# A change to a kernel

A Trainium2 kernel in raw Bass. Each change is traced through the code before it is run; then its result is given, and at the end why.

## The inputs

From the reference program:

~~~python
D_MODEL = 1024
BATCH = 1
SEQ = 1024
DEPTH = 1
CHUNK = 64
GDN_HEADS = 4
GDN_DK = 128
GDN_DV = 128
GDN_QK = GDN_HEADS * GDN_DK
GDN_VW = GDN_HEADS * GDN_DV
CONV_K = 4
FX_HEADS = 8
FX_DH = 64
FX_W = FX_HEADS * FX_DH
Q_BLOCK = 128
PEER_HEADS = 8
PEER_NKEYS = 128
PEER_DKEY = 256
PEER_TOPK = 16
PEER_NEXPERTS = PEER_NKEYS * PEER_NKEYS
PEER_TOKEN_BLOCK = 128
DEEPNORM_ALPHA = (2.0 * DEPTH) ** 0.25
DEEPNORM_BETA = (8.0 * DEPTH) ** -0.25
IN_SIZES = (GDN_QK, GDN_QK, GDN_VW, GDN_VW, GDN_HEADS, GDN_HEADS, FX_W, FX_W, FX_W, FX_HEADS, D_MODEL, D_MODEL)
IN_WIDTH = sum(IN_SIZES)
IN_VALUE_SEGMENTS = (2, 8)
kernel_name = 'hybrid_gdn_fox_peer_deepnorm'
_drawn_inputs = setup_inputs
def setup_inputs(seed: int = 0) -> dict:
    key = jax.random.key(seed)
    ks = jax.random.split(key, 20)
    f32 = jnp.float32
    L = DEPTH
    beta = DEEPNORM_BETA
    col_scale = np.ones((IN_WIDTH,), np.float32)
    off = np.cumsum((0,) + IN_SIZES)
    for seg in IN_VALUE_SEGMENTS:
        col_scale[off[seg]:off[seg + 1]] = beta
    nrm = jax.random.normal
    x = nrm(ks[0], (BATCH, SEQ, D_MODEL), f32)
    w_in = nrm(ks[1], (L, D_MODEL, IN_WIDTH), f32) * (D_MODEL ** -0.5) * jnp.asarray(col_scale)
    gdn_conv_w = nrm(ks[2], (L, CONV_K, 2 * GDN_QK + GDN_VW), f32) * (CONV_K ** -0.5)
    gdn_a_log = jnp.log(jax.random.uniform(ks[3], (L, GDN_HEADS), f32, 1.0, 16.0))
    dt = jnp.exp(jax.random.uniform(ks[4], (L, GDN_HEADS), f32, math.log(1e-3), math.log(1e-1)))
    gdn_dt_bias = dt + jnp.log(-jnp.expm1(-dt))
    gdn_norm_w = 1.0 + 0.02 * nrm(ks[5], (L, GDN_DV), f32)
    fox_f_bias = 2.0 + 0.1 * nrm(ks[6], (L, FX_HEADS), f32)
    w_out_gdn = nrm(ks[7], (L, GDN_VW, D_MODEL), f32) * (GDN_VW ** -0.5) * beta
    w_out_fox = nrm(ks[8], (L, FX_W, D_MODEL), f32) * (FX_W ** -0.5) * beta
    w_o = nrm(ks[9], (L, D_MODEL, D_MODEL), f32) * (D_MODEL ** -0.5) * beta
    ln1_g = 1.0 + 0.02 * nrm(ks[10], (L, D_MODEL), f32)
    ln1_b = 0.02 * nrm(ks[11], (L, D_MODEL), f32)
    peer_wq = nrm(ks[12], (L, D_MODEL, PEER_HEADS * PEER_DKEY), f32) * (D_MODEL ** -0.5)
    peer_keys = nrm(ks[13], (L, PEER_HEADS, 2, PEER_NKEYS, PEER_DKEY // 2), f32) * ((PEER_DKEY // 2) ** -0.5)
    peer_u = nrm(ks[14], (L, PEER_NEXPERTS, D_MODEL), f32) * (D_MODEL ** -0.5)
    peer_v = nrm(ks[15], (L, PEER_NEXPERTS, D_MODEL), f32) * beta
    ln2_g = 1.0 + 0.02 * nrm(ks[16], (L, D_MODEL), f32)
    ln2_b = 0.02 * nrm(ks[17], (L, D_MODEL), f32)
    return {'x': x, 'w_in': w_in, 'gdn_conv_w': gdn_conv_w, 'gdn_a_log': gdn_a_log, 'gdn_dt_bias': gdn_dt_bias, 'gdn_norm_w': gdn_norm_w, 'fox_f_bias': fox_f_bias, 'w_out_gdn': w_out_gdn, 'w_out_fox': w_out_fox, 'w_o': w_o, 'ln1_g': ln1_g, 'ln1_b': ln1_b, 'peer_wq': peer_wq, 'peer_keys': peer_keys, 'peer_u': peer_u, 'peer_v': peer_v, 'ln2_g': ln2_g, 'ln2_b': ln2_b}
def setup_inputs(seed=0):
    import zlib
    import numpy as np
    out = dict(_drawn_inputs(seed))
    spreads = {}
    factors = {'gdn_norm_w': 4.391, 'fox_f_bias': 35.928, 'ln2_g': 8.16, 'ln2_b': 8.214}
    for name, (base, spread) in spreads.items():
        noise = np.random.default_rng([zlib.crc32(name.encode()), seed]).standard_normal(out[name].shape)
        drawn = base * np.exp(spread * noise) if base else spread * noise
        out[name] = __import__('jax').numpy.asarray(drawn.astype(out[name].dtype))
    for name, factor in factors.items():
        out[name] = (out[name] * factor).astype(out[name].dtype)
    return out
~~~

## The kernel

This version passes the check below. Parts that the changes do not touch are left out, as marked.

~~~python
import concourse.bass as bass
from concourse import mybir
from contextlib import ExitStack
F32 = mybir.dt.float32
U32 = mybir.dt.uint32
ALU = mybir.AluOpType
ACT = mybir.ActivationFunctionType
AX = mybir.AxisListType
D = 1024
SEQ = 1024
P = 128
KB = D // P
T = 256
NB = SEQ // T
TT = T // P
NT = SEQ // P
GH = 4
FH = 8
# ... lines 19 to 24 left out
ROWS = 96
BETA0, FOX0 = 32, 64
LEVELS = 6
MA = (FH // 2) * 2 * TT
ARENA = 16070
NR = 15
LAG = 8
PROJECT = ([("sm", 0)] + [("conv", c) for c in range(13)] + [("z", 0), ("z", 1), ("rT", 0)]
           + [("fqk", c) for c in range(8)] + [("fv", 0), ("fv", 1)])
DELTA = [u for c in range(TT) for u in
         [("prod", c)] + [("lev", LEVELS * c + l) for l in range(LEVELS)] + [("wu", c), ("ws", c), ("o", c), ("og", c)]]
ATTEND = [("att", m) for m in range(MA + 1)] + [("ot", 0)]
MERGE = [("mix", i) for i in range(8)] + [("wo", i) for i in range(2 * TT)] + [("ln", tt) for tt in range(TT)]
# ... lines 38 to 44 stand in the diff
        units.append((kind, 0, i))
        upto = (n + 1) * len(beside) // len(DELTA)
        units += [(k, 0, j) for k, j in beside[done:upto]]
        done = upto
    units += [(kind, 0, i) for kind, i in ATTEND[-1:] + MERGE]
    for b in range(NB):
        if b:
            units += [(kind, b, i) for kind, i in DELTA + ATTEND + MERGE]
        after = PROJECT if b + 1 < NB else []
        done = 0
        for n, (kind, i) in enumerate(CHOOSE):
            units.append((kind, b, i))
            upto = min(len(after), max(0, (n - 1) * len(after) // (len(CHOOSE) - 4)))
            units += [(k, b + 1, j) for k, j in after[done:upto]]
            done = max(done, upto)
        assert done == len(after)
    return units
UNITS = order()
SHARE = {"sm": 8.0, "conv": 3.5, "z": 5.0, "rT": 1.5, "fqk": 3.5, "fv": 5.0, "prod": 18.0, "lev": 5.0, "wu": 4.0,
         "ws": 3.0, "o": 4.0, "og": 8.0, "att": 4.0, "ot": 4.0, "mix": 9.0, "wo": 6.0, "ln": 9.0,
         "top": 3.5, "cand": 6.5, "sel": 6.5, "idx": 3.0}
def share(kind, b):
    return SHARE[kind] * (1.0 + 0.7 * b if kind == "att" else 1.0)
def pace():
    first = UNITS.index(("idx", 0, 0))
    last = UNITS.index(("idx", NB - 1, 0))
    total = sum(share(kind, b) for kind, b, i in UNITS[first + 1:last + 1])
    dots, toks = [0], [0]
    ready, run, lately = 0, 0.0, 0
    for n, (kind, b, i) in enumerate(UNITS):
        if kind == "sel":
# ... lines 76 to 80 left out
        else:
            run += share(kind, b)
# ... lines 83 to 97 left out
    fetch = []
    for n in range(NT):
        stored = UNITS.index(("sel", n // TT, 0)) + 1
        late = next(s for s in range(len(dots)) if dots[s] >= P * (n - 1) + 64) if n else 0
        fetch.append(max(stored, late))
    for n in range(NT):
        assert begun[n] > dotted[n] and (n == 0 or begun[n] > summed[n - 1])
        assert n < 3 or fetch[n] >= summed[n - 3] + 2
        assert fetch[n] <= next(s for s in range(len(dots)) if dots[s] > P * n)
# ... lines 107 to 117 left out
    return dots, toks, dotted, begun, summed, fetch, upos, vpos
DOTS, TOKS, DOTTED, BEGUN, SUMMED, FETCH, UPOS, VPOS = pace()
U_AT, V_AT = {p: k for k, p in enumerate(UPOS)}, {p: k for k, p in enumerate(VPOS)}
PITEMS = ([("sm", 0)] + [("qkv", c) for c in range(12)] + [("z", q) for q in range(4)]
          + [("fqk", c) for c in range(8)] + [("fv", q) for q in range(4)])
def home(name, n):
    if name == "pq":
# ... lines 125 to 135 stand in the diff
    return value
LOADS = item_loads()
def build(nc, x, xT, w_qkv, w_z, w_sm, w_fqk, w_fv, w_mix, w_out, w_pq, conv_w, bias96, alog96,
          norm_w, ln, eu, ev, out):
    ctx = ExitStack()
    with ctx:
# ... lines 142 to 147 left out
        def dram(name, *shape):
            return nc.dram_tensor(name, list(shape), F32, kind="Internal").ap()
        B = [ctx.enter_context(nc.psum_tensor(f"bank{i}", [P, 512], F32)) for i in range(8)]
        BY = B[6:8]
# ... lines 152 to 159 left out
        levmask = sb("levmask", [P, LEVELS + 1, P])
# ... lines 161 to 171 left out
        wslot = sb("wslot", [P, 2, 4096])
# ... lines 173 to 175 left out
        ring = sb("ring", [P, NR, D])
# ... lines 177 to 198 left out
        oTg = r.take(GH, T)
# ... lines 200 to 207 left out
        sm = [r.take(T, rows=ROWS) for _ in range(6)]
# ... lines 209 to 221 left out
        cand = Region(r.at).take(TT, 256)
# ... lines 223 to 236 left out
        kd, kbg, vb, vn, u, wT = kn, kbT, vt, qn, Tm, Pm
        o, og, osq = DTs, kbT, vt
# ... lines 239 to 253 left out
        xTs0, Osb0, oTf0 = (ring[:, 2 * k:2 * k + n, :] for k, n in ((0, 2), (1, 1), (2, 1)))
        xTs0 = xTs0.rearrange("p a (k t) -> p (a k) t", t=T)
        Osb0 = Osb0.rearrange("p a (k t) -> p (a k) t", t=512)
        oTf0 = oTf0.rearrange("p a (k t) -> p (a k) t", t=T)
        fkst0, kh0 = ring[:, 5, 0:512], ring[:, 5, 512:1024]
        fvs0_, cB0 = ring[:, 6, :], ring[:, 7, 0:512]
        vh0, sx0 = ring[:, 7, 512:1024], ring[:, 8, 0:512]
        pT0, cBd0 = ring[:, 8, 512:768], ring[:, 8, 768:1024]
# ... lines 262 to 267 stand in the diff
        Osb, kh, vh, cB = ([a] + [v] * (NB - 1) for a, v in ((Osb0, Osb_), (kh0, kh_), (vh0, vh_), (cB0, cB_)))
        sx, pT, cBd, oTf = ([a] + [v] * (NB - 1) for a, v in ((sx0, sx_), (pT0, pT_), (cBd0, cBd_), (oTf0, oTf_)))
        PN, PF = [BY] + [B[4:6]] * (NB - 1), [BY] + [B[2:4]] * (NB - 1)
        SB = [[BY[0:1], BY[0:1]]] + [[B[0:2], B[2:4]]] * (NB - 1)
        TB = [BY[1:2]] + [B[4:6]] * (NB - 1)
# ... lines 273 to 279 left out
        sg = r.take(2, 2, T)
        mt = r.take(2, T)
# ... lines 282 to 289 left out
        g = {k: sem("g_" + k) for k in (
            "sq", "ssum", "norm", "qk", "diff", "exps", "prod", "scaled", "kbg", "x0", "t0p",
            "t0", "ms", "lp", "lpe", "lt", "lx", "wu", "wte", "ws", "vn", "o", "S",
            "osq", "ss", "rt", "og", "ogt", "oT")}
# ... lines 294 to 296 left out
        s_T, s_Te, s_O, s_Oe = sem("s_T"), sem("s_Te"), sem("s_O"), sem("s_Oe")
        s_OT, s_OTe = sem("s_OT"), sem("s_OTe")
        s_ga, s_gb2, s_sga, s_sg, s_yb, s_mix = (sems(n) for n in ("s_ga", "s_gb2", "s_sga", "s_sg", "s_yb", "s_mix"))
# ... lines 300 to 303 left out
        s_row, s_dot, s_vq = sems("s_row", NR), sem("s_dot"), sem("s_vq")
        s_gel, s_wm, s_wT, s_w32, s_yev = (sem(n) for n in ("s_gel", "s_wm", "s_wT", "s_w32", "s_yev"))
        s_yv, s_ys, s_y, s_out, s_h = sem("s_yv"), sem("s_ys"), sem("s_y"), sems("s_out", 3), sems("s_hc", 3)
        block = ctx.enter_context(nc.Block())
        def flat(v):
# ... lines 309 to 315 stand in the diff
            return PB * b + MIXED[kind] + i
        @block.sync
        def _(sp):
            for dst, src in ((cw[:, :, :], conv_w), (bias_c[:, :], bias96), (alog_c[:, :], alog96),
                             (normB[:, :], norm_w.to_broadcast([P, P]))):
                sp.dma_start(dst, src).then_inc(s_cst, 16)
            for k in range(2):
                sp.dma_start(ln2B[:, k, :], ln[2 + k:3 + k, :].to_broadcast([P, D])).then_inc(s_cst, 16)
# ... lines 324 to 330 stand in the diff
                dst = weights(name, n) if name != "sm" else weights(name, n)[:, 0:KB * ROWS]
                sp.dma_start(dst.rearrange("p (k c) -> p k c", k=src.shape[1]), src).then_inc(s_w[half][q], 16)
            def fetch_xT(b):
                sp.dma_start(xTs[b], xT[:, b * T:(b + 1) * T].rearrange("(k p) t -> p k t", p=P)).then_inc(s_xT, 16)
            def next_items(b, first, n):
                for item in range(first + 4, first + 4 + n):
                    if item < len(PITEMS):
                        fetch(*PITEMS[item])
            def sm_(b, i):
                sp.wait_ge(s_proj, projected(b, "sm", 0))
                next_items(b, 0, 1)
            def conv(b, c):
                if c < 12:
                    sp.wait_ge(s_proj, projected(b, "conv", c))
                    next_items(b, 1 + c, 1)
                if c == 3:
                    sp.wait_ge(s_rows, b + 1)
                    sp.dma_start(d_rows[:, b * T:(b + 1) * T], rows).then_inc(s_rowst, 16)
            def z(b, i):
                sp.wait_ge(s_proj, projected(b, "z", i))
                next_items(b, 13 + 2 * i, 2)
            def fqk(b, c):
                sp.wait_ge(s_proj, projected(b, "fqk", c))
                next_items(b, 17 + c, 1)
            def gates(tile):
                for dst, r0 in ((gB, 0), (bB, BETA0)):
                    for h in range(GH):
                        sp.dma_start(dst[:, h, :], d_rows[r0 + h:r0 + h + 1, tile * P:(tile + 1) * P]
                                     .to_broadcast([P, P])).then_inc(s_gb, 16)
            def rT(b, i):
                sp.wait_ge(s_rowst, 16 * (b + 1))
# ... lines 362 to 369 stand in the diff
                    sp.wait_ge(s_proj, PB * (b + 1))
                    fetch("mix", 1)
            def wu(b, c):
                if c + 1 < TT:
                    sp.wait_ge(g["wu"], TT * b + c + 1)
                    gates(TT * b + c + 1)
            def head(b, i):
                W, par = T * (b + 1), i % 2
                sp.dma_start(kh[b][:, par, 0:W], d_fk[i, :, 0:W]).then_inc(s_att[par], 16)
                sp.dma_start(vh[b][:, par, 0:W // P, :], d_fv[0:W, i * P:(i + 1) * P]
                             .rearrange("(k p) d -> p k d", p=P)).then_inc(s_att[par], 16)
            def forget(b, i, j):
                W, row = T * (b + 1), FOX0 + 2 * i + j
                sp.dma_start(cB[b][:, j, 0:W], d_rows[row:row + 1, 0:W].to_broadcast([P, W])).then_inc(s_cb[j], 16)
            def att(b, m):
                i, mm = m // 4, m % 4
                if m == 0:
                    if b:
                        sp.wait_ge(g["oT"], TT * (b + 1))
                    for j in range(2):
                        sp.wait_ge(s_fkst[j], 16 * 2 * (b + 1))
                    sp.wait_ge(s_fvst, 32 * (b + 1))
                    head(b, 0)
                    for j in range(2):
                        forget(b, 0, j)
                    if b:
                        sp.dma_start(xTm[b], xT[:, b * T:(b + 1) * T].rearrange("(k p) t -> p k t", p=P)
# ... lines 397 to 403 stand in the diff
                if mm % 2 and i + 1 < FH // 2:
                    sp.wait_ge(s_sc[1], (MA // 2) * b + m // 2 + 1)
                    forget(b, i + 1, mm // 2)
            def ot(b, i):
                sp.wait_ge(s_Oe, MA * (b + 1))
                sp.wait_ge(g["oT"], TT * (b + 1))
                sp.dma_start(h1, x[b * T:(b + 1) * T, :].rearrange("(t p) d -> p t d", p=P)).then_inc(s_xn, 16)
                for k in range(2):
                    sp.dma_start(ln1B[:, k, :], ln[k:k + 1, :].to_broadcast([P, D])).then_inc(s_xn, 16)
                if b + 1 < NB:
# ... lines 414 to 420 stand in the diff
            def wo(b, i):
                nh, tt = divmod(i, TT)
                if tt == TT - 1:
                    sp.wait_ge(s_nat, 2 * TT * b + i + 1)
                    if nh == 0:
                        for n in range(3):
                            fetch("pq", n)
                    elif b + 1 < NB:
                        for item in range(4):
                            fetch(*PITEMS[item])
            def ln_(b, tt):
                if tt == TT - 1:
                    sp.wait_ge(s_h1, TT * (b + 1))
                    sp.dma_start(d_h1[b * T:(b + 1) * T, :].rearrange("(t p) d -> p t d", p=P), h1).then_inc(s_h1st, 16)
            def scored(b, i):
                sp.wait_ge(s_scr, PH * b + i + 1)
                for n in (2 * i + 3, 2 * i + 4):
                    if n < 2 * PH:
                        fetch("pq", n)
            def top(b, n):
                if n == 0:
                    scored(b, 0)
            def sel(b, i):
                if i + 1 < PH:
                    scored(b, i + 1)
# ... lines 446 to 453 stand in the diff
            for n in range(3):
                sp.wait_ge(s_out[n], 16 * len(range(n, NT, 3)))
        @block.gpsimd
        def _(pool):
            pool.memset(ones[:, :], 1.0)
# ... lines 459 to 474 left out
            for l in range(LEVELS + 1):
# ... lines 476 to 489 left out
            def place_free(p):
                if p - NR in U_AT:
                    pool.wait_ge(s_dot, U_AT[p - NR] + 1)
                elif p - NR in V_AT:
                    pool.wait_ge(s_vq, V_AT[p - NR] // 4 + 1)
            def gather_u(k):
                n, c = divmod(k, SEL)
# ... lines 497 to 499 left out
                pool.indirect_dma_start(
                    out=ring[:, UPOS[k] % NR, :], out_offset=None, in_=eu,
# ... lines 502 to 504 left out
            def gather_v(k):
                n, i = divmod(k, P)
# ... lines 507 to 510 left out
                pool.indirect_dma_start(
                    out=ring[:, VPOS[k] % NR, :], out_offset=None, in_=ev,
# ... lines 513 to 522 left out
        def _(act):
            act.wait_ge(s_const, 1)
            act.wait_ge(s_cst, 16 * 6)
            act.activation(alog_c[:, :], alog_c[:, :], ACT.Exp).then_inc(s_cst2, 1)
            def experts(s):
                for n in range(NT):
# ... lines 529 to 536 left out
                    if s == BEGUN[n]:
                        act.wait_ge(s_wT, n + 1)
                        act.activation(wide32[:, :].rearrange("p (j r) -> p j r", j=4)[:, :, 0:1024:33],
                                       BY[0][:, 0:P].rearrange("p (j m) -> p j m", j=4), ACT.Copy).then_inc(s_w32, 1)
# ... lines 541 to 546 left out
            def sm_(b, i):
                act.wait_ge(s_smE, b + 1)
                act.activation(sm[2], sm[1], ACT.Exp, scale=-1.0)
                act.activation(sm[5], sm[0], ACT.Exp, scale=-1.0).then_inc(s_smX, 1)
                act.wait_ge(s_smU, b + 1)
                act.activation(sm[4], sm[3], ACT.Ln).then_inc(s_smL, 1)
            def conv(b, c):
# ... lines 554 to 558 left out
                if c < 12:
                    act.wait_ge(s_proj, projected(b, "conv", c))
# ... lines 561 to 565 left out
            def conv_on_pe(b, c):
                ci = 12 * (b - 1) + c
                if c < 12:
                    r = c % 2
                    act.wait_ge(s_proj, projected(b, "conv", c))
# ... lines 571 to 580 left out
                if c < 12:
                    act.wait_ge(s_cv, ci)
                    for k in range(4):
                        last = act.activation(diag[:, k, :], ident[:, :], ACT.Copy, scale=cw[:, c, k:k + 1])
# ... lines 585 to 590 left out
            def rT(b, i):
# ... lines 592 to 594 left out
            def fqk(b, c):
                i = c // 2
                act.wait_ge(s_proj, projected(b, "fqk", c))
                if c % 2 == 0:
                    act.activation(fqS[:, i, :], PF[b][0][:, 0:T], ACT.Copy, scale=FD ** -0.5).then_inc(s_fev[0], 1)
# ... lines 600 to 613 left out
            def prod(b, c):
# ... lines 615 to 619 left out
                act.activation(nr, nr, ACT.Exp, scale=-0.5).then_inc(g["norm"], 1)
                act.wait_ge(g["diff"], n + 1)
                act.activation(egB, gB, ACT.Exp)
                act.activation(DT, DT, ACT.Exp)
                act.activation(gd, gd, ACT.Exp)
                act.activation(egc, colS[:, 0:GH], ACT.Exp)
                act.activation(vt, qkvS[:, 8:12, c * P:(c + 1) * P], ACT.Copy).then_inc(g["exps"], 1)
            def lev(b, cl):
                c, l = divmod(cl, LEVELS)
                n = TT * b + c
                if l == 0:
                    act.wait_ge(g["prod"], n + 1)
                    for h in range(GH):
                        act.activation(kd[:, h, :], B[2][:, h * P:(h + 1) * P], ACT.Copy, scale=gd[:, h:h + 1])
                        last = act.activation(vb[:, h, :], B[3][:, h * P:(h + 1) * P], ACT.Copy,
                                              scale=colS[:, BETA0 + h:BETA0 + h + 1])
                    last.then_inc(g["scaled"], 1)
                    act.wait_ge(g["t0p"], n + 1)
                    act.activation(flat(Tm), B[1][:, :], ACT.Copy).then_inc(g["t0"], 1)
                act.wait_ge(g["lp"], n * LEVELS + l + 1)
                act.activation(flat(Pm), B[4][:, :], ACT.Copy).then_inc(g["lpe"], 1)
            def wu(b, c):
                act.wait_ge(g["wu"], TT * b + c + 1)
                act.activation(flat(wT), B[1][:, :], ACT.Copy).then_inc(g["wte"], 1)
            def o_(b, c):
# ... lines 645 to 648 left out
            def og_(b, c):
# ... lines 650 to 653 left out
                act.activation(oTg[:, :, c * P:(c + 1) * P],
                               B[0][:, :].rearrange("p (a b) -> p a b", a=GH), ACT.Copy).then_inc(g["oT"], 1)
            def att(b, m):
                if m < MA:
                    r, w = m % 2, (TT * b + m % TT + 1) * P
                    act.wait_ge(s_sc[r], (MA // 2) * b + m // 2 + 1)
                    act.activation(sx[b][:, r, 0:w], sx[b][:, r, 0:w], ACT.Exp, bias=nm[:, r:r + 1],
                                   accum_out=rsum[:, r:r + 1]).then_inc(s_ex[r], 1)
                if m:
                    nk = TT * b + (m - 1) % TT + 1
                    act.wait_ge(s_T, MA * b + m)
                    act.wait_ge(s_O, MA * b + m - 1)
                    for k0 in range(0, nk, 4):
                        k1 = min(nk, k0 + 4)
                        last = act.activation(flat(pT[b][:, k0:k1, :]), TB[b][k0 // 4][:, 0:(k1 - k0) * P], ACT.Copy)
                    last.then_inc(s_Te, 1)
            def ot(b, i):
                for tt in range(TT):
# ... lines 672 to 678 stand in the diff
                act.activation(sg[:, j, 0, :], B[3 * j][:, 0:T], ACT.Sigmoid).then_inc(s_sga[j], 1)
                act.wait_ge(s_gb2[j], done + 1)
                act.activation(sg[:, j, 1, :], B[3 * j + 2][:, 0:T], ACT.Sigmoid).then_inc(s_sg[j], 1)
            def ln_(b, tt):
                act.wait_ge(s_var, TT * b + tt + 1)
# ... lines 684 to 697 left out
            def top(b, n):
# ... lines 699 to 701 left out
            def cand_(b, i):
                if i + 1 < PH:
                    queries(PH * b + i + 1)
            def sel(b, i):
                it = PH * b + i
                act.wait_ge(s_gx, it + 1)
                act.activation(bv, bv, ACT.Exp).then_inc(s_gxe, 1)
                if i + 1 < PH:
                    scores(it + 1)
            def idx(b, i):
                act.wait_ge(s_iT, b + 1)
                if b >= 2:
                    act.wait_ge(s_vq, (P // 4) * TT * (b - 1))
# ... lines 715 to 721 stand in the diff
                    work[kind](b, i)
                experts(s + 1)
            for s in range(len(UNITS) + 1, len(DOTS)):
                experts(s)
        @block.vector
        def _(dve):
# ... lines 728 to 742 left out
            def moments(v, stats, mean_var):
# ... lines 744 to 748 left out
                return dve.tensor_scalar(mean_var[:, 1:2], mean_var[:, 1:2], 1e-5, None, ALU.add)
            def normed(v, gb, mean_var):
                dve.reciprocal(mean_var[:, 1:2], mean_var[:, 1:2])
# ... lines 752 to 756 left out
                return dve.tensor_tensor(v, v, gb[:, 1, :], ALU.add)
            def experts(s):
                for n in range(NT):
# ... lines 760 to 763 left out
                    if s == SUMMED[n] + 1:
                        dve.wait_ge(s_vq, (P // 4) * (n + 1))
                        for k in range(2):
                            last = dve.scalar_tensor_tensor(y[:, k * 512:(k + 1) * 512], y[:, k * 512:(k + 1) * 512],
                                                            ALPHA, BY[k][:, :], ALU.mult, ALU.add)
# ... lines 769 to 775 left out
                for k in range(DOTS[s - 1], DOTS[s]):
                    n, c = divmod(k, SEL)
# ... lines 778 to 782 left out
                    row = ring[:, p % NR, :]
                    dve.tensor_tensor_reduce(
                        out=row, in0=row, in1=h_cur[:, n % 3, :], scale=1.0, scalar=0.0,
                        op0=ALU.mult, op1=ALU.add, accum_out=dots[:, n % 2, c:c + 1]).then_inc(s_dot, 1)
            def sm_(b, i):
                dve.wait_ge(s_proj, projected(b, "sm", 0))
                dve.wait_ge(s_rowst, 16 * b)
                V, A, E, U, L, XS = sm
                dve.tensor_scalar(V, B[4][0:ROWS, 0:T], bias_c[:, :], None, ALU.add)
# ... lines 792 to 795 left out
                dve.tensor_scalar(U, E, 1.0, None, ALU.add).then_inc(s_smU, 1)
                dve.drain()
                dve.tensor_scalar(A, U, -1.0, None, ALU.add)
# ... lines 799 to 804 left out
                dve.reciprocal(A, A)
# ... lines 806 to 825 left out
                dve.tensor_tensor_scan(rows[FOX0:FOX0 + FH, :], onesr[FOX0:FOX0 + FH, :], U[FOX0:FOX0 + FH, :],
                                       fcarry[FOX0:FOX0 + FH, :], ALU.mult, ALU.add).then_inc(s_rows, 1)
                dve.drain()
                dve.tensor_copy(fcarry[FOX0:FOX0 + FH, :], rows[FOX0:FOX0 + FH, T - 1:T])
            def conv(b, c):
# ... lines 831 to 845 left out
            def prod(b, c):
# ... lines 847 to 878 left out
            def lev(b, cl):
                c, l = divmod(cl, LEVELS)
                n = TT * b + c
                dve.drain()
                if l == 0:
                    dve.wait_ge(g["prod"], n + 1)
# ... lines 885 to 893 left out
                    dve.wait_ge(g["scaled"], n + 1)
                    for h in range(GH):
                        last = dve.tensor_scalar(kbg[:, h, :], B[2][:, h * P:(h + 1) * P], be[:, h:h + 1], None, ALU.mult)
                    last.then_inc(g["kbg"], 1)
                    dve.drain()
                    dve.wait_ge(g["t0"], n + 1)
                dve.wait_ge(g["lt"], n * LEVELS + l + 1)
                if l < LEVELS - 1:
                    dve.tensor_tensor(flat(Tm), flat(Tm), B[1][:, :], ALU.subtract)
                dve.tensor_tensor(flat(X), flat(X), B[0][:, :], ALU.subtract).then_inc(g["lx"], 1)
                if l + 2 < LEVELS:
                    dve.tensor_tensor(MS[:, l % 2, :, :], MT, levmask[:, l + 3:l + 4, :].to_broadcast([P, GH, P]),
                                      ALU.mult).then_inc(g["ms"], 1)
            def wu(b, c):
                dve.drain()
                dve.wait_ge(g["wu"], TT * b + c + 1)
                dve.tensor_copy(flat(u), B[2][:, :])
            def ws(b, c):
                dve.drain()
                dve.wait_ge(g["ws"], TT * b + c + 1)
                dve.tensor_tensor(flat(vn), flat(u), B[3][:, :], ALU.subtract).then_inc(g["vn"], 1)
            def o_(b, c):
                dve.wait_ge(g["o"], TT * b + c + 1)
                for h in range(GH):
                    last = dve.scalar_tensor_tensor(state[:, h, :], state[:, h, :], egB[:, h, P - 1:P],
                                                    B[5][:, h * P:(h + 1) * P], ALU.mult, ALU.add)
                last.then_inc(g["S"], 1)
            def og_(b, c):
                n = TT * b + c
                dve.wait_ge(g["osq"], n + 1)
                dve.tensor_reduce(ss, osq, AX.X, ALU.add)
                dve.drain()
                dve.tensor_scalar(ss, ss, 1.0 / P, 1e-6, ALU.mult, ALU.add).then_inc(g["ss"], 1)
                dve.wait_ge(g["rt"], n + 1)
                dve.reciprocal(rs4, rs4)
                dve.drain()
                for h in range(GH):
                    dve.scalar_tensor_tensor(og[:, h, :], o[:, h, :], rs4[:, h:h + 1], normB[:, :], ALU.mult, ALU.mult)
                dve.drain()
                dve.wait_ge(s_natev[c], 4 * b + 1)
                dve.tensor_tensor(flat(og), flat(og), zs[:, c, :], ALU.mult).then_inc(g["og"], 1)
            def att(b, m):
                if m == 0 and b:
                    dve.wait_ge(g["oT"], TT * (b + 1))
                if m < MA:
                    i, mm, r = m // 4, m % 4, m % 2
                    j, qt = divmod(mm, TT)
                    nk = TT * b + qt + 1
                    if qt == 0:
                        dve.wait_ge(s_cb[j], 16 * (4 * b + i + 1))
                        dve.tensor_tensor(cBd[b], cB[b][:, j, b * T:(b + 1) * T].rearrange("p (a b) -> p a b", a=TT),
                                          negup[:, None, :].to_broadcast([P, TT, P]), ALU.add)
                        dve.drain()
                    dve.wait_ge(s_S[r], (MA // 2) * b + m // 2 + 1)
                    dve.wait_ge(s_T, max(0, MA * b + m - 1))
                    n_full = (nk - 1) * P
                    for k0 in range(0, n_full, 512):
                        k1 = min(n_full, k0 + 512)
                        dve.tensor_tensor(sx[b][:, r, k0:k1], SB[b][r][k0 // 512][:, 0:k1 - k0], cB[b][:, j, k0:k1],
# ... lines 953 to 957 left out
                    dve.tensor_reduce(nm[:, r:r + 1], sx[b][:, r, 0:nk * P], AX.X, ALU.max, negate=True).then_inc(s_sc[r], 1)
                if m:
                    i, mm, r = (m - 1) // 4, (m - 1) % 4, (m - 1) % 2
                    j, qt = divmod(mm, TT)
                    dve.wait_ge(s_O, MA * b + m)
                    dve.reciprocal(rinv[:, r:r + 1], rsum[:, r:r + 1])
# ... lines 964 to 976 stand in the diff
                nh, tt = divmod(i, TT)
                if i == 0:
                    dve.wait_ge(s_xn, 48 * (b + 1))
                part = h1[:, tt, nh * 512:(nh + 1) * 512]
                dve.wait_ge(s_nat, 2 * TT * b + i + 1)
                dve.scalar_tensor_tensor(part, part, ALPHA, B[4 + tt][:, :], ALU.mult, ALU.add).then_inc(s_natev[tt], 1)
            def ln_(b, tt):
# ... lines 984 to 987 left out
            def top(b, n):
                i, j = divmod(n, 2)
# ... lines 990 to 998 left out
            def cand_(b, i):
                dve.drain()
                for tt in range(TT):
                    dve.tensor_tensor(cand[:, tt, :].rearrange("p (a b) -> p a b", a=TOPK),
                                      tv[:, 0, tt, :, None].to_broadcast([P, TOPK, TOPK]),
                                      tv[:, 1, tt, None, :].to_broadcast([P, TOPK, TOPK]), ALU.add)
                dve.drain()
                for tt in range(TT):
                    top16(cand[:, tt, :], bv[:, tt, :], bi[:, tt, :])
# ... lines 1008 to 1016 left out
            def sel(b, i):
                it, e0 = PH * b + i, TT * b % (2 * TT)
                for src, f, k in ((ba, fa, 0), (bb, fb, 1)):
# ... lines 1020 to 1028 left out
                    dve.tensor_reduce(flat(f), eq, AX.X, ALU.add)
                    dve.drain()
                dve.scalar_tensor_tensor(eidx[:, e0:e0 + TT, i, :], fa, float(P), fb, ALU.mult, ALU.add)
                dve.scalar_tensor_tensor(eidf[:, :, i * TOPK:(i + 1) * TOPK], fa, float(P), fb, ALU.mult, ALU.add)
                dve.wait_ge(s_gxe, it + 1)
                dve.tensor_reduce(gsum, bv, AX.X, ALU.add)
                dve.drain()
                dve.reciprocal(gsum, gsum)
                dve.drain()
# ... lines 1038 to 1044 stand in the diff
                experts(s + 1)
            for s in range(len(UNITS) + 1, len(DOTS)):
                experts(s)
        @block.tensor
        def _(pe):
            pe.wait_ge(s_const, 1)
            def experts(s):
                for n in range(NT):
                    if s == BEGUN[n]:
                        pe.wait_ge(s_wm, n + 1)
                        pe.wait_ge(s_yev, n)
                        pe.transpose(BY[0][:, 0:P], wgt[:, :], ident[:, :]).then_inc(s_wT, 1)
                        pe.wait_ge(s_w32, n + 1)
                for q in range(TOKS[s - 1] // 4, TOKS[s] // 4):
# ... lines 1059 to 1062 left out
                    for k in range(2):
                        for j in range(4):
                            at = (32 * j + m) * 32
                            last = pe.matmul(BY[k][32 * j:32 * j + 32, :], wide32[:, at:at + 32],
                                             ring[:, VPOS[4 * q + j] % NR, k * 512:(k + 1) * 512],
                                             start=(m == 0), stop=(m == 31))
                    last.then_inc(s_vq, 1)
            def arrived(b, name, n):
                half, q, size = home(name, n)
                pe.wait_ge(s_w[half][q], 16 * LOADS[b, name, n])
            def block_mm(bank, w, rhs, nk=KB, k0=0):
                for k in range(nk):
                    last = pe.matmul(bank, w[:, k0 + k, :], rhs[:, k, :], start=(k == 0), stop=(k == nk - 1))
                return last
# ... lines 1077 to 1084 left out
            def item(name, n, k):
                return weights(name, n).rearrange("p (k c) -> p k c", k=k)
            def sm_(b, i):
                pe.wait_ge(s_xT, 16 * (b + 1))
                arrived(b, "sm", 0)
                for k in range(2):
                    pe.wait_ge(s_natev[k], 4 * b)
                w = weights("sm", 0)[:, 0:KB * ROWS].rearrange("p (k c) -> p k c", k=KB)
                block_mm(B[4][0:ROWS, 0:T], w, xTs[b]).then_inc(s_proj, 1)
            def conv(b, c):
                if c < 12:
                    arrived(b, "qkv", c)
# ... lines 1097 to 1099 left out
                    block_mm(B[2 + c % 2][:, 0:T], item("qkv", c, KB), xTs[b]).then_inc(s_proj, 1)
# ... lines 1101 to 1110 left out
            def by_token(b, name, i):
                for q in (2 * i, 2 * i + 1):
                    arrived(b, name, q)
                    w = item(name, q, 2)
                    for kk in range(2):
                        k = 2 * q + kk
                        for tt in range(TT):
                            last = pe.matmul(PN[b][tt][:, :], xTs[b][:, k, tt * P:(tt + 1) * P], w[:, kk, :],
# ... lines 1119 to 1126 left out
            def rT(b, i):
# ... lines 1128 to 1134 left out
            def fqk(b, c):
                arrived(b, "fqk", c)
# ... lines 1137 to 1140 left out
                block_mm(PF[b][c % 2][:, 0:T], item("fqk", c, KB), xTs[b]).then_inc(s_proj, 1)
# ... lines 1142 to 1148 left out
            def prod(b, c):
# ... lines 1150 to 1169 left out
                heads(B[5], kn, qn).then_inc(g["prod"], 1)
            def lev(b, cl):
                c, l = divmod(cl, LEVELS)
# ... lines 1173 to 1177 left out
                now = n * LEVELS + l
# ... lines 1179 to 1183 left out
                if l < LEVELS - 1:
                    heads(B[1], X, Pm)
                heads(B[0], Pm, X).then_inc(g["lt"], 1)
            def wu(b, c):
                n = TT * b + c
                pe.wait_ge(g["lx"], n * LEVELS + LEVELS)
                pe.wait_ge(g["kbg"], n + 1)
                heads(B[1], kbg, X)
                heads(B[2], X, vb).then_inc(g["wu"], 1)
            def ws(b, c):
                n = TT * b + c
                pe.wait_ge(g["wte"], n + 1)
                pe.wait_ge(g["S"], n)
                heads(B[3], wT, state).then_inc(g["ws"], 1)
            def o_(b, c):
                pe.wait_ge(g["vn"], TT * b + c + 1)
                for h in range(GH):
                    s = slice(h * P, (h + 1) * P)
                    pe.matmul(B[4][:, s], qg[:, h, :], state[:, h, :], start=True, stop=False)
                    pe.matmul(B[4][:, s], QK[:, h, :], vn[:, h, :], start=False, stop=True)
                heads(B[5], kd, vn).then_inc(g["o"], 1)
            def og_(b, c):
                n = TT * b + c
                pe.wait_ge(g["og"], n + 1)
                transpose4(B[0], og).then_inc(g["ogt"], 1)
            def att(b, m):
# ... lines 1210 to 1212 left out
                elif m == 0:
                    for k in range(2):
                        pe.wait_ge(s_natev[k], 2)
                if m < MA:
                    i, mm, r = m // 4, m % 4, m % 2
                    j, qt = divmod(mm, TT)
# ... lines 1219 to 1221 left out
                    pe.wait_ge(s_sc[r], (MA // 2) * b + m // 2)
# ... lines 1223 to 1225 left out
                    for k0 in range(0, w, 512):
                        k1 = min(w, k0 + 512)
                        last = pe.matmul(SB[b][r][k0 // 512][:, 0:k1 - k0], fqS[rows_, i, qt * P:(qt + 1) * P],
                                         kh[b][rows_, i % 2, k0:k1], start=True, stop=True)
                    last.then_inc(s_S[r], 1)
                if m:
                    i, mm, r = (m - 1) // 4, (m - 1) % 4, (m - 1) % 2
                    j, qt = divmod(mm, TT)
                    nk = TT * b + qt + 1
                    pe.wait_ge(s_ex[r], (MA // 2) * b + (m - 1) // 2 + 1)
                    pe.wait_ge(s_Oe, MA * b + m - 1)
                    for k in range(nk):
                        last = pe.transpose(TB[b][k // 4][:, (k % 4) * P:(k % 4 + 1) * P],
                                            sx[b][:, r, k * P:(k + 1) * P], ident[:, :])
                    last.then_inc(s_T, 1)
                    pe.wait_ge(s_Te, MA * b + m)
                    for k in range(nk):
# ... lines 1243 to 1248 stand in the diff
                pe.wait_ge(g["S"], TT * (b + 1))
                for tt in range(TT):
                    transpose4(B[4 + tt % 2], Osb[b][:, tt, :].rearrange("p (a b) -> p a b", a=4)).then_inc(s_OT, 1)
            def mix(b, i):
                j, done = i % 2, 4 * b + i // 2
# ... lines 1254 to 1261 stand in the diff
                block_mm(bo_, w, oTg, nk=4, k0=16)
                block_mm(bb_, w, xTm[b], k0=8).then_inc(s_gb2[j], 1)
                pe.wait_ge(s_sga[j], done + 1)
                block_mm(ba_, w, oTf[b], nk=4, k0=20).then_inc(s_yb[j], 1)
            def wo(b, i):
                nh, tt = divmod(i, TT)
                if i == 0:
                    for j in range(2):
                        pe.wait_ge(s_mix[j], 4 * (b + 1))
                arrived(b, "wo", nh)
                pe.wait_ge(s_natev[tt], 4 * b + 2 + nh)
                w = item("wo", nh, KB)
# ... lines 1274 to 1277 left out
            def ln_(b, tt):
# ... lines 1279 to 1283 left out
            def queries(b, i):
                pe.wait_ge(s_pqe, PH * b + i)
                for j in range(2):
                    arrived(b, "pq", 2 * i + j)
                    last = block_mm(B[0][:, j * T:(j + 1) * T], item("pq", 2 * i + j, 9), h1T)
                last.then_inc(s_pq, 1)
            def scores(b, i):
                pe.wait_ge(s_pqe, PH * b + i + 1)
                pe.wait_ge(s_sce, PH * b + i)
                for j in range(2):
                    w = item("pq", 2 * i + j, 9)
# ... lines 1295 to 1299 left out
            def top(b, n):
# ... lines 1301 to 1304 left out
            def cand_(b, i):
                if i + 1 < PH:
                    queries(b, i + 1)
            def sel(b, i):
                if i + 1 < PH:
                    scores(b, i + 1)
            def idx(b, i):
                pe.wait_ge(s_sel, PH * (b + 1))
                for tt in range(TT):
# ... lines 1314 to 1320 stand in the diff
                    work[kind](b, i)
                experts(s + 1)
            for s in range(len(UNITS) + 1, len(DOTS)):
                experts(s)
def kernel(x, w_in, gdn_conv_w, gdn_a_log, gdn_dt_bias, gdn_norm_w, fox_f_bias, w_out_gdn, w_out_fox,
# ... lines 1326 to 1343 left out
    arrays = {
# ... lines 1345 to 1351 left out
        "w_mix": np.ascontiguousarray(np.concatenate(
# ... lines 1353 to 1355 left out
        "w_pq": np.ascontiguousarray(np.concatenate([blocks(np.asarray(peer_wq)[0], 128), keys], 2)),
# ... lines 1357 to 1360 left out
        "ln": np.ascontiguousarray(np.concatenate([ln1_g, ln1_b, ln2_g, ln2_b], 0)),
# ... lines 1362 to 1365 left out
    aps = {k: nc.dram_tensor("in_" + k, v.shape, mybir.dt.from_np(v.dtype), kind="ExternalInput").ap()
           for k, v in arrays.items()}
    out = nc.dram_tensor("out", (SEQ, D), F32, kind="ExternalOutput").ap()
# ... lines 1369 to 1371 left out
~~~

## The check

Each version is built for the chip and then run in the instruction-level simulator with its race detector on. The run must end, and the outputs must be finite and agree with the reference within bounds. A version can fail by a data race, a semaphore race, a deadlock, NaN or inf, wrong values, a read of memory that it has not written, or a refusal by the build. The simulator fills memory that was never written with NaN and refuses most reads of bytes that still belong to an earlier tile.

## Change 1, to the kernel above

~~~diff
--- before.py
+++ after.py
@@ -38,7 +38,9 @@
 CHOOSE = [u for i in range(PH) for u in (("top", 2 * i), ("top", 2 * i + 1), ("cand", i), ("sel", i))] + [("idx", 0)]
 def order():
     early = [("sm", 0)] + [("conv", c) for c in range(13)] + [("rT", 0)]
-    beside = [u for u in PROJECT if u not in early] + ATTEND[:-1]
+    beside = [u for u in PROJECT if u not in early]
+    for m in range(MA + 1):
+        beside += [("att", m)] + ([("gt", m // 2)] if m % 2 else [])
     units = [(kind, 0, i) for kind, i in early]
     done = 0
     for n, (kind, i) in enumerate(DELTA):
@@ -125,11 +127,16 @@
         return 0, n % 3, 9 * P
     if name in ("mix", "wo"):
         return n % 2, 0, 24 * P if name == "mix" else 32 * P
+    if name == "gt":
+        return 0, n % 2, 16 * P
+    if name == "mo":
+        return 1, n % 4, 8 * P
     return 1, PITEMS.index((name, n)) % 4, 8 * P
 def item_loads():
     count, value = {}, {}
     for b in range(NB):
-        for name, n in PITEMS + [("mix", i) for i in range(8)] + [("wo", 0), ("wo", 1)] + [("pq", n) for n in range(16)]:
+        merge = [("mix", i) for i in range(8)] if b else [("gt", i) for i in range(8)] + [("mo", i) for i in range(8)]
+        for name, n in PITEMS + merge + [("wo", 0), ("wo", 1)] + [("pq", n) for n in range(16)]:
             half, q, _ = home(name, n)
             count[half, q] = count.get((half, q), 0) + 1
             value[b, name, n] = count[half, q]
@@ -262,6 +269,7 @@
         fkst0, kh0, cB0, sx0 = (v.rearrange("p (a b) -> p a b", a=2) for v in (fkst0, kh0, cB0, sx0))
         pT0, cBd0 = (v.rearrange("p (a b) -> p a b", a=2) for v in (pT0, cBd0))
         vh0 = vh0.rearrange("p (a b c) -> p a b c", a=2, b=TT)
+        sg0 = ring[:, 9:13, :].rearrange("p a (i k t) -> p (a i) k t", i=2, k=2)
         xTs, xTm = [xTs0] + [xTs_] * (NB - 1), [xTs0] + [xTm_] * (NB - 1)
         fkst = [fkst0] + [fkst_] * (NB - 1)
         fvs = [[fvs0_[:, 0:512], fvs0_[:, 512:1024]]] + [fvs_] * (NB - 1)
@@ -309,7 +317,7 @@
             return v.rearrange("p a b -> p (a b)")
         def weights(name, n):
             half, q, size = home(name, n)
-            return wslot[:, half, q * (9 if half == 0 else 8) * P:q * (9 if half == 0 else 8) * P + size]
+            return wslot[:, half, q * size:(q + 1) * size]
         PB = 25
         MIXED = {"sm": 1, "conv": 2, "z": 14, "fqk": 16, "fv": 24}
         def projected(b, kind, i):
@@ -324,7 +332,8 @@
             def source(name, n):
                 return {"sm": lambda: w_sm, "z": lambda: w_z[:, 2 * n:2 * n + 2, :], "fv": lambda: w_fv[:, 2 * n:2 * n + 2, :],
                         "wo": lambda: w_out[n], "qkv": lambda: w_qkv[n], "fqk": lambda: w_fqk[n],
-                        "mix": lambda: w_mix[n], "pq": lambda: w_pq[n]}[name]()
+                        "mix": lambda: w_mix[n], "gt": lambda: w_mix[n][:, 0:16, :], "mo": lambda: w_mix[n][:, 16:24, :],
+                        "pq": lambda: w_pq[n]}[name]()
             def fetch(name, n):
                 half, q, size = home(name, n)
                 src = source(name, n)
@@ -362,8 +371,17 @@
                 for j in range(2):
                     sp.wait_ge(s_mix[j], 4 * b)
                 gates(TT * b)
+                if b == 0:
+                    fetch("gt", 0)
+                    fetch("gt", 1)
+            def gt(b, i):
+                sp.wait_ge(s_gb2[i % 2], i // 2 + 1)
+                if i + 2 < 8:
+                    fetch("gt", i + 2)
+                elif i == 7:
+                    fetch("wo", 0)
             def prod(b, c):
-                if c == 0:
+                if c == 0 and b:
                     sp.wait_ge(s_scr, PH * b)
                     fetch("mix", 0)
                 if c == 0 and b:
@@ -397,7 +415,8 @@
                                      ).then_inc(s_xTm, 16)
                     else:
                         sp.wait_ge(s_proj, PB)
-                        fetch("mix", 1)
+                        for n in range(4):
+                            fetch("mo", n)
                 if mm == 0 and i + 1 < FH // 2:
                     sp.wait_ge(s_O, MA * b + m)
                     head(b, i + 1)
@@ -414,7 +433,12 @@
                     fetch_xT(b + 1)
             def mix(b, i):
                 sp.wait_ge(s_yb[i % 2], 4 * b + i // 2 + 1)
-                if i < 6:
+                if b == 0:
+                    if i < 4:
+                        fetch("mo", i + 4)
+                    elif i == 7:
+                        fetch("wo", 1)
+                elif i < 6:
                     fetch("mix", i + 2)
                 else:
                     fetch("wo", i - 6)
@@ -446,8 +470,8 @@
             fetch_xT(0)
             for item in range(4):
                 fetch(*PITEMS[item])
-            work = {"sm": sm_, "conv": conv, "z": z, "fqk": fqk, "rT": rT, "prod": prod, "wu": wu, "att": att, "ot": ot,
-                    "mix": mix, "wo": wo, "ln": ln_, "top": top, "sel": sel}
+            work = {"sm": sm_, "conv": conv, "z": z, "fqk": fqk, "rT": rT, "prod": prod, "wu": wu, "att": att, "gt": gt,
+                    "ot": ot, "mix": mix, "wo": wo, "ln": ln_, "top": top, "sel": sel}
             for kind, b, i in UNITS:
                 if kind in work:
                     work[kind](b, i)
@@ -672,7 +696,15 @@
                     act.wait_ge(s_OT, TT * b + tt + 1)
                     act.activation(oTf[b][:, :, tt * P:(tt + 1) * P],
                                    B[4 + tt % 2][:, :].rearrange("p (a b) -> p a b", a=4), ACT.Copy).then_inc(s_OTe, 1)
+            def gt(b, i):
+                j, done = i % 2, i // 2
+                act.wait_ge(s_ga[j], done + 1)
+                act.activation(sg0[:, i, 0, :], BY[0][:, T:2 * T], ACT.Exp, scale=-1.0).then_inc(s_sga[j], 1)
+                act.wait_ge(s_gb2[j], done + 1)
+                act.activation(sg0[:, i, 1, :], BY[1][:, T:2 * T], ACT.Exp, scale=-1.0).then_inc(s_sg[j], 1)
             def mix(b, i):
+                if b == 0:
+                    return
                 j, done = i % 2, 4 * b + i // 2
                 act.wait_ge(s_ga[j], done + 1)
                 act.wait_ge(s_mix[j], done)
@@ -715,7 +747,7 @@
                 act.activation(idxT[:, TT * b % (2 * TT):TT * b % (2 * TT) + TT, :],
                                B[0][:, 0:TT * P].rearrange("p (a b) -> p a b", a=TT), ACT.Copy).then_inc(s_ixT, 1)
             work = {"sm": sm_, "conv": conv, "z": z, "rT": rT, "fqk": fqk, "fv": fv, "prod": prod, "lev": lev, "wu": wu,
-                    "o": o_, "og": og_, "att": att, "ot": ot, "mix": mix, "ln": ln_, "top": top, "cand": cand_,
+                    "o": o_, "og": og_, "att": att, "ot": ot, "gt": gt, "mix": mix, "ln": ln_, "top": top, "cand": cand_,
                     "sel": sel, "idx": idx}
             for s, (kind, b, i) in enumerate(UNITS):
                 if kind in work:
@@ -964,13 +996,20 @@
                     dve.drain()
                     dve.tensor_scalar(Osb[b][:, qt, i * P + FD * j:i * P + FD * (j + 1)], TB[b][0][:, 0:FD],
                                       rinv[:, r:r + 1], None, ALU.mult).then_inc(s_Oe, 1)
+            def gt(b, i):
+                dve.wait_ge(s_sga[i % 2], i // 2 + 1)
+                dve.wait_ge(s_sg[i % 2], i // 2 + 1)
+                dve.tensor_scalar(sg0[:, i, :, :], sg0[:, i, :, :], 1.0, None, ALU.add)
+                dve.drain()
+                dve.reciprocal(sg0[:, i, :, :], sg0[:, i, :, :])
             def mix(b, i):
                 j, done = i % 2, 4 * b + i // 2
+                gates = sg[:, j, :, :] if b else sg0[:, i, :, :]
                 dve.drain()
                 dve.wait_ge(s_sg[j], done + 1)
                 dve.wait_ge(s_yb[j], done + 1)
                 for k in range(2):
-                    dve.tensor_tensor(mt[:, k, :], sg[:, j, k, :], B[3 * j + 1 - k][:, 0:T], ALU.mult)
+                    dve.tensor_tensor(mt[:, k, :], gates[:, k, :], B[3 * j + 1 - k][:, 0:T], ALU.mult)
                 dve.drain()
                 dve.tensor_tensor(mixT[:, i, :], mt[:, 0, :], mt[:, 1, :], ALU.add).then_inc(s_mix[j], 1)
             def wo(b, i):
@@ -1038,7 +1077,7 @@
                 dve.tensor_tensor(gate[:, e0:e0 + TT, i, :], bv,
                                   gsum[:, :, None].to_broadcast([P, TT, TOPK]), ALU.mult).then_inc(s_sel, 1)
             work = {"sm": sm_, "conv": conv, "prod": prod, "lev": lev, "wu": wu, "ws": ws, "o": o_, "og": og_, "att": att,
-                    "mix": mix, "wo": wo, "ln": ln_, "top": top, "cand": cand_, "sel": sel}
+                    "gt": gt, "mix": mix, "wo": wo, "ln": ln_, "top": top, "cand": cand_, "sel": sel}
             for s, (kind, b, i) in enumerate(UNITS):
                 if kind in work:
                     work[kind](b, i)
@@ -1243,6 +1282,15 @@
                         last = pe.matmul(TB[b][0][:, 0:FD], pT[b][:, k, :], vh[b][:, i % 2, k, FD * j:FD * (j + 1)],
                                          start=(k == 0), stop=(k == nk - 1))
                     last.then_inc(s_O, 1)
+            def gt(b, i):
+                j, done = i % 2, i // 2
+                arrived(b, "gt", i)
+                if i:
+                    pe.wait_ge(s_sga[1 - j], (i - 1) // 2 + 1)
+                    pe.wait_ge(s_sg[1 - j], (i - 1) // 2 + 1)
+                w = item("gt", i, 16)
+                block_mm(BY[0][:, T:2 * T], w, xTs[b]).then_inc(s_ga[j], 1)
+                block_mm(BY[1][:, T:2 * T], w, xTs[b], k0=8).then_inc(s_gb2[j], 1)
             def ot(b, i):
                 pe.wait_ge(s_Oe, MA * (b + 1))
                 pe.wait_ge(g["oT"], TT * (b + 1))
@@ -1254,8 +1302,14 @@
                 if i == 0:
                     pe.wait_ge(s_OTe, TT * (b + 1))
                     pe.wait_ge(s_xTm, 16 * b)
+                pe.wait_ge(s_mix[j], done)
+                if b == 0:
+                    arrived(b, "mo", i)
+                    w = item("mo", i, 8)
+                    block_mm(B[3 * j + 1][:, 0:T], w, oTg, nk=4)
+                    block_mm(B[3 * j][:, 0:T], w, oTf[b], nk=4, k0=4).then_inc(s_yb[j], 1)
+                    return
                 arrived(b, "mix", i)
-                pe.wait_ge(s_mix[j], done)
                 w = item("mix", i, 24)
                 ba_, bo_, bb_ = (B[3 * j + k][:, 0:T] for k in range(3))
                 block_mm(ba_, w, xTm[b]).then_inc(s_ga[j], 1)
@@ -1314,7 +1368,7 @@
                     last = pe.transpose(B[0][:, tt * P:(tt + 1) * P], eidf[:, tt, :], ident[:, :])
                 last.then_inc(s_iT, 1)
             work = {"sm": sm_, "conv": conv, "z": z, "rT": rT, "fqk": fqk, "fv": fv, "prod": prod, "lev": lev, "wu": wu,
-                    "ws": ws, "o": o_, "og": og_, "att": att, "ot": ot, "mix": mix, "wo": wo, "ln": ln_, "top": top,
+                    "ws": ws, "o": o_, "og": og_, "att": att, "ot": ot, "gt": gt, "mix": mix, "wo": wo, "ln": ln_, "top": top,
                     "cand": cand_, "sel": sel, "idx": idx}
             for s, (kind, b, i) in enumerate(UNITS):
                 if kind in work:
~~~

### Trace

1. Hunks in order.
   - `order`: block 0 gets units `gt 0..7`, each after an odd `att`.
   - `home`/`item_loads`: `gt` in half 0, two slots of 16*P; `mo` in half 1, four slots of 8*P; block 0 loads these instead of `mix`.
   - `sg0` over ring rows 9 to 12. `weights` offset becomes `q * size`.
   - SP: new sources; `gt 0, 1` fetched at `rT`; new `gt`; `prod` skips block 0; `att 0` fetches `mo 0..3`; `mix` fetches `mo 4..7` and `wo 1`.
   - ACT: `gt` does Exp from `BY[0][:, T:2*T]` and `BY[1][:, T:2*T]`; `mix` returns for block 0.
   - DVE: `gt` does 1 + e, then reciprocal; `mix` picks `sg0`.
   - PE: `gt` writes those two half banks; `mix` has a block 0 branch; `s_mix` wait moved.

2. Unit order. MA = 4*2*2 = 16, so `att` runs 0..16, and odd m = 1..15 gives `gt 0..7`: eight units. `beside` holds 12 projections, 17 `att` and 8 `gt`, 37 in all. DELTA has 22 units, with `upto = (n+1)*37//22`. `gt i` sits at index 14+3i and the next `att` at 15+3i. The last chunk begins at 21*37//22 = 35 and ends at 37, so after the last DELTA unit come `gt 7` (35) and `att 16` (36), adjacent. `gt 3`/`att 8` (23, 24) and `gt 4`/`att 9`'s predecessor `att 10` (26, 27) are adjacent too.

3. Does `pace` trip on `SHARE` lacking "gt"? The total is summed over `UNITS[first + 1:last + 1]`, after block 0's `idx`, where no `gt` stands. The branch that leads to `run += share(kind, b)` depends on lines 76 to 80, which are left out; accumulating only after `first` would match the total. No fault is shown.

4. Weight slots. For `pq` size is 9*P, for half 1 items 8*P, so `q * size` equals the old offset; `mix` and `wo` have q = 0. `gt` slots cover 0..2047 and 2048..4095 of the 4096 in half 0. `gt 2` overwrites slot 0 after `s_gb2[0] >= 1`, when `gt 0`'s last matmul has completed. `wo 0` takes all of half 0 after `s_gb2[1] >= 4`; the Trainium skill's TensorE page says matmuls complete in program order, so `gt 6` is done too. `mo 0..3` wait for `s_proj >= 25`, all of block 0's projections. `mo 4` waits for `s_yb[0] >= 1`. `wo 1` waits for `s_yb[1] >= 4`, after every `mo`. Per-slot counts follow the issue order: q0 of half 0 sees gt 0, 2, 4, 6, wo 0. Closed.

5. Can a cycle form? SP's `gt i` waits for PE's `gt i`, which needs a load issued at `rT` or at `gt i-2`, and `s_sga/s_sg[1-j]` from ACT's previous `gt`. ACT's `att m` needs PE's `att m` only. DVE's `gt` waits on ACT alone. For i=7: `s_sga[0] >= 4`, raised by `gt 6`. No cycle. In block 1, `done = 4` matches the four increments per j from block 0.

6. Arithmetic. `sg0[:, i]` is 2 by 256, eight of them making 4 rows of 1024. 1/(1+exp(-x)) is the sigmoid. `mix` multiplies gate 0 with B[3j+1] (oTg with `mo` k 0..3, originally k 16..19) and gate 1 with B[3j] (oTf, k 4..7, originally 20..23). DVE's `gt` has a drain between add and reciprocal, and `mix` begins with one. Values hold. The printed ring uses for block 0 end at row 8; lines 239 to 253 are left out and may name others.

7. BY[0] before `gt`: is DVE still reading the scores of `att m`? PE's `att m` waits `s_Te >= m`; ACT raises that after waiting on `s_sc[r]` for the same m, which follows DVE's score reads. For m = 15, `s_Te >= 15` comes after `s_sc[1] >= 8`. That access is ordered.

8. BY[1] before `gt`: PE ends `att m` with the `s_O` matmul; DVE then reads `TB[b][0][:, 0:FD]`, which is BY[1] in block 0, and raises `s_Oe`. PE's `gt` waits only `arrived` and the previous gate's `s_sga`/`s_sg`, then writes BY[0] and BY[1][:, T:2*T]. No wait on `s_Oe >= m` stands before the BY[1] write. The eight matmuls into BY[0] leave DVE time, but where `gt` directly follows `att` nothing orders the two. Columns differ; the bank is the same.

9. After `gt`: what keeps PE off BY[0] and BY[1] until ACT has read the gates? Only the next `gt` waits on `s_sga` and `s_sg`. Take `gt 7` then `att 16`. PE finishes the BY[1] matmuls, raising `s_gb2[1]` to 4. `att 16` has no score matmul (m = MA). It waits `s_ex[1] >= 8`, raised by ACT in `att 15`, and `s_Oe >= 15`, raised by DVE in `att 15` for m-1 = 14. Neither follows `gt 7`. Then come two `pe.transpose(TB[b][0]...)` into BY[1][:, 0:256], while ACT, woken by `s_gb2[1] >= 4`, reads BY[1][:, 256:512]. Both follow the end of the BY[1] matmuls, so the accesses are likely to overlap in time, not merely in theory.

10. Does disjointness of columns save it? The Trainium skill's PSUM page says two engines on the same bank and 32-partition quadrant at once raise a collision even at disjoint columns, and that PSUM must be guarded by bank and quadrant. Both accesses span all 128 partitions. The kernel follows this elsewhere: DVE's `kbg` read of B[2] waits `g["scaled"]`, after ACT's read of the same bank.

11. The same at `gt 3`/`att 8`: the score matmul writes BY[0][:, 0:128] with no wait on ACT's `s_sga` for that gate, then the transposes enter BY[1]. Lines 1219 to 1221 are left out, but the hunks do not alter them, and ACT's `gt` did not exist when they were written.

12. `mix` in block 0: B[0], B[1], B[3] and B[4] are free after `s_OTe` and `g["oT"]`; `s_mix[j]` guards reuse. Ordered.

13. Weighing: loads, counters and values close. The fault is the sharing of BY[0] and BY[1] by column halves between attention and gates without waits. Met soonest by order are the BY[1] write against DVE's `Osb` read and the BY[0] score write against ACT's gate read; the surest in time is `att 16`'s transpose against `gt 7`'s read. The forecast is a PSUM bank conflict; a pass would need the check to compare bytes only.

Verdict before the run: it fails with a data race (chance of passing: 21 in 100).

### Result

The version failed with a data race.

~~~text
PsumBankConflict: PSUM bank conflict (core 0): DVE READ(bank7) and the earlier PE WRITE(bank7) both use PSUM bank 7, partitions 0-31, and nothing orders them: the earlier instruction is PE instruction #318 and engine DVE is only synchronized with PE instructions through #308.
Prior Instruction I-19055 :  PE Matmult out=[dt.float32@bank7_set+256:[[512, 128], [1, 256]]] in=[dt.float32@ring_set+256:[[15360, 128], [1, 256]], dt.float32@wslot_set+1152:[[8192, 128], [1, 128]]] start_tensor_calc=False stop_tensor_calc=False tile_size=(128, 128) tile_position=(0, 0) 
Current Instruction I-11285 : DVE TensorScalarPtr out=[dt.float32@ring_set+2048:[[15360, 128], [1, 64]]] in=[dt.float32@bank7_set:[[512, 128], [1, 64]], dt.float32@rinv_set:[[2, 128], [1, 1]]] op0=AluOpType.mult reverse0=False op1=AluOpType.bypass reverse1=False apply_transpose=False is_tensor_scalar_addr=False is_scalar_tensor_tensor=False is_tensor_tensor_scan=False negate_second_output=False  update:S[s_Oe]++1
~~~

## Trying a fix

Step 8 found it. Bank 7 is `BY[1]`: DVE's current instruction reads columns 0 to 63 for `Osb`, and PE #318 is the earlier `gt` matmul into columns 256 to 511; DVE is synchronized only through #308. Steps 9 and 11 need the later half guarded too.

~~~diff
--- before.py
+++ after.py
@@ -1253,4 +1253,8 @@
                     for k in range(2):
                         pe.wait_ge(s_natev[k], 2)
+                if b == 0 and m and m % 2 == 0:
+                    n = m // 2 + 1
+                    pe.wait_ge(s_sga[n % 2], n // 2)
+                    pe.wait_ge(s_sg[n % 2], n // 2)
                 if m < MA:
                     i, mm, r = m // 4, m % 4, m % 2
@@ -1286,7 +1290,5 @@
                 j, done = i % 2, i // 2
                 arrived(b, "gt", i)
-                if i:
-                    pe.wait_ge(s_sga[1 - j], (i - 1) // 2 + 1)
-                    pe.wait_ge(s_sg[1 - j], (i - 1) // 2 + 1)
+                pe.wait_ge(s_Oe, 2 * i + 1)
                 w = item("gt", i, 16)
                 block_mm(BY[0][:, T:2 * T], w, xTs[b]).then_inc(s_ga[j], 1)
~~~

`gt i` follows `att 2i+1`, whose DVE part raises `s_Oe` to 2i+1, so its bank writes now follow the `Osb` read. Each even `att` from 2 to 16 waits for ACT's reads of the preceding gate; at 16, `n` is 9, giving slot 1 and count 4. Every awaited increment comes from an earlier unit, so no cycle appears. The main remaining risk is a left-out user of ring rows 9 to 12. Chance of passing: 79 in 100.

The patched version passed the check.

The pass bears out both halves as a set: `s_Oe` before each gate's writes, and `s_sga` and `s_sg` before the next even `att`. It was not run on a chip, and neither half was tested alone. The patch cures the fault and keeps the units and banks of the change. The `s_Oe` wait also holds back the `BY[0]` matmuls, which do not need it, so their overlap with DVE's read is given up.

## Why change 1 failed

The rule that decides it goes by bank and quadrant, not by column, in the Trainium skill's PSUM page as in the message. Before the change only attention used these banks at this point, and PE's `att` waits, on `s_sc`, on `s_Te` and on `s_Oe` at the preceding count among them, protected them.

On a chip an overlap in time raises `PSUM_COLLISION` and spoils the read, so it is a real hazard.

The trace in hindsight. The forecast was right. Step 8 decided it and names the reported pair exactly; step 13 lists it among the soonest met, while calling the pair of step 9 surest, which the run did not reach.

Step 2: "`gt 4`/`att 9`'s predecessor `att 10`" is false; `att 10` comes after `att 9`, at index 27 against 25. Step 5: "ACT's `att m` needs PE's `att m` only" is false; it also waits on DVE's `s_sc[r]`.

Steps 3, 6 and 11 lean on left-out lines. The pass shows that `pace` and ring rows 9 to 12 hold in the patched version. The pairs of steps 9 and 11 are ordered there by the waits at each even `att`; no run reported them.

To carry over. When new matmuls borrow unused columns of a PSUM bank that another unit still reads, look for an order, by a wait or a chain of waits, that puts the first write after every other engine's earlier read of that bank in the quadrants written, and the old unit's next write there after the new reader.
